# A change to a kernel

A Trainium2 kernel in Tile. Each change is traced through the code before it is run; then its result is given, and at the end why.

## The inputs

From the reference program:

~~~python
D_MODEL = 1024
BATCH = 1
SEQ = 1024
DEPTH = 1
CTX_LEN = 256
GRID_W = 64
RET_HEADS = 4
RET_DK = 128
RET_DV = 128
RET_QK = RET_HEADS * RET_DK
RET_V = RET_HEADS * RET_DV
DIFF_HEADS = 4
DIFF_HD = 64
DIFF_DV = 2 * DIFF_HD
DIFF_QK = DIFF_HEADS * 2 * DIFF_HD
DIFF_V = DIFF_HEADS * DIFF_DV
MIX_WIDTH = RET_V + DIFF_V
IN_COLS = 2 * RET_QK + 2 * RET_V + 2 * DIFF_QK + DIFF_V
D_FF = 2816
CONV_WIDTH = 3
CHUNK = 128
Q_BLOCK = 128
ROPE_BASE = 10000.0
EPS = 1e-6
GN_EPS = 1e-5
N_MOD = 6
kernel_name = "hybrid_retention_diffattn_dit_layer"
_drawn_inputs = setup_inputs
def setup_inputs(seed: int = 0) -> dict:
    key = jax.random.key(seed)
    ks = jax.random.split(key, 20)
    f32 = jnp.float32
    D = D_MODEL
    a = 5.0 + jnp.arange(RET_HEADS, dtype=f32)
    base_logit = jnp.log(2.0 ** a - 1.0)
    return {
        "x": jax.random.normal(ks[0], (BATCH, SEQ, D), f32),
        "c": jax.random.normal(ks[1], (BATCH, D), f32),
        "ctx": jax.random.normal(ks[2], (BATCH, CTX_LEN, D), f32),
        "c_ctx": jax.random.normal(ks[3], (D,), f32),
        "w_mod": jax.random.normal(ks[4], (DEPTH, D, N_MOD * D), f32) * (0.5 * D ** -0.5),
        "b_mod": jax.random.normal(ks[5], (DEPTH, N_MOD * D), f32) * 0.02,
        "norm1_g": 1.0 + 0.02 * jax.random.normal(ks[6], (DEPTH, D), f32),
        "w_in": jax.random.normal(ks[7], (DEPTH, D, IN_COLS), f32) * D ** -0.5,
        "ret_decay_logit": base_logit[None, None, :] + 0.1 * jax.random.normal(ks[8], (DEPTH, 2, RET_HEADS), f32),
        "ret_gn_g": 1.0 + 0.02 * jax.random.normal(ks[9], (DEPTH, 2, RET_V), f32),
        "diff_lambda": 0.1 * jax.random.normal(ks[10], (DEPTH, 4, DIFF_HD), f32),
        "diff_subln_g": 1.0 + 0.02 * jax.random.normal(ks[11], (DEPTH, DIFF_V), f32),
        "w_out": jax.random.normal(ks[12], (DEPTH, MIX_WIDTH, D), f32) * MIX_WIDTH ** -0.5,
        "norm2_g": 1.0 + 0.02 * jax.random.normal(ks[13], (DEPTH, D), f32),
        "w_up": jax.random.normal(ks[14], (DEPTH, D, 2 * D_FF), f32) * D ** -0.5,
        "conv_w": jax.random.normal(ks[15], (DEPTH, CONV_WIDTH, 2 * D_FF), f32) * CONV_WIDTH ** -0.5,
        "conv_b": 0.02 * jax.random.normal(ks[16], (DEPTH, 2 * D_FF), f32),
        "w_down": jax.random.normal(ks[17], (DEPTH, D_FF, D), f32) * D_FF ** -0.5,
        "final_g": 1.0 + 0.02 * jax.random.normal(ks[18], (D,), f32),
    }
def setup_inputs(seed=0):
    import zlib
    import numpy as np
    out = dict(_drawn_inputs(seed))
    spreads = {}
    factors = {'norm1_g': 6.214,
     'ret_gn_g': 8.0,
     'diff_lambda': 5.072,
     'diff_subln_g': 8.0,
     'norm2_g': 8.0,
     'conv_b': 8.0,
     'final_g': 2.903}
    for name, (base, spread) in spreads.items():
        noise = np.random.default_rng([zlib.crc32(name.encode()), seed]).standard_normal(out[name].shape)
        drawn = base * np.exp(spread * noise) if base else spread * noise
        out[name] = __import__('jax').numpy.asarray(drawn.astype(out[name].dtype))
    for name, factor in factors.items():
        out[name] = (out[name] * factor).astype(out[name].dtype)
    return out
~~~

## The kernel

This version passes the check below. Parts that the changes do not touch are left out, as marked.

~~~python
import itertools
from contextlib import ExitStack, nullcontext
import concourse.bass as bass
import concourse.tile as tile
from concourse import mybir
from concourse._compat import with_exitstack
F32 = mybir.dt.float32
F32R = mybir.dt.float32r
BF16 = mybir.dt.bfloat16
AF = mybir.ActivationFunctionType
ALU = mybir.AluOpType
AX = mybir.AxisListType
PSUM = bass.MemoryType.PSUM
DRAM = bass.MemoryType.DRAM
P = 128
D = 1024
KD = D // P
# ... lines 18 to 53 left out
OPS = dict(S="scores", M="least", E="exp", R="ratio", C="combine", T="turn", K="turned", V="values", O="out", Q="square", f="rstd", n="norm", Y="final", h="high", l="low")
# ... lines 55 to 63 left out
    ctxt: bass.AP,
    cols: bass.AP,
    rows: bass.AP,
    consts: bass.AP,
    rope: bass.AP,
    w_mod: bass.AP,
    w_mod2: bass.AP,
    w_in: bass.AP,
    w_out: bass.AP,
    w_up: bass.AP,
    w_down: bass.AP,
    out: bass.AP,
):
    nc = tc.nc
    mm = nc.tensor.matmul
    kp = ctx.enter_context(tc.tile_pool(name="kp", bufs=1))
    edge = ctx.enter_context(tc.tile_pool(name="edge", bufs=1, side="right"))
    dr = ctx.enter_context(tc.tile_pool(name="dr", bufs=1, space=DRAM))
    cl = kp.tile([P, NCOLS], F32, name="cl")
    nc.sync.dma_start(out=cl, in_=cols)
    def pad(pool, n):
        nc.vector.memset(pool.tile([P, n // 4], F32, name="pad", bufs=1), 0.0)
    pad(kp, 96)
    pad(edge, 224)
    ident = kp.tile([P, P], F32, name="ident")
    nc.sync.dma_start(out=ident, in_=consts[:, K_ID : K_ID + P])
    mhalf = kp.tile([P, 32], F32, name="mhalf")
    nc.vector.memset(mhalf, -0.5)
    ones = kp.tile([P, P], F32, name="ones")
    nc.vector.memset(ones, 1.0)
    def rsqrt(out_ap, in_ap, mul, eps, n):
        nc.vector.tensor_scalar(out=out_ap, in0=in_ap, scalar1=mul, scalar2=eps, op0=ALU.mult, op1=ALU.add)
        nc.gpsimd.tensor_tensor(out=out_ap, in0=out_ap, in1=mhalf[:, :n], op=ALU.pow)
    def in_order(start):
        last = {}
        for ins in nc.cur_bb.bb.instructions[start:]:
            if ins.engine not in FORCE:
                continue
            if ins.engine in last:
                tc.add_manual_dep(ins, last[ins.engine].name, mybir.DependencyInfo(mybir.DependencyClass.NoSync, mybir.DependencyReason.DATA), reason="order")
            last[ins.engine] = ins
    def passes(ps, lt, rt, first, last, more=False):
        lh, ll = lt
        rh, rl = rt
        mm(ps, lh, rh, start=first, stop=False, skip_group_check=more)
        mm(ps, lh, rl, start=False, stop=False, skip_group_check=more)
        mm(ps, ll, rh, start=False, stop=last, skip_group_check=more)
    rqk_d = [dr.tile([P, 2, L], F32, name=f"rqk{h}") for h in range(H)]
    kvg_d = [dr.tile([P, H, 3, 2, P], F32, name=f"kvg{g}") for g in range(NKT // 2)]
    g1_d = dr.tile([P, D], F32, name="g1d")
    g2_d = dr.tile([P, D], F32, name="g2d")
    dq_d = [dr.tile([64, 2, 2, L], F32, name=f"dq{h}") for h in range(H)]
    dk_d = [dr.tile([64, 2, 2, LK], F32, name=f"dk{h}") for h in range(H)]
    dv_d = dr.tile([LK, 512], F32, name="dvd")
    x1_d = [dr.tile([P, D], F32, name=f"x1d{t}") for t in range(NT)]
    M = NF // 2
    a_d = [[dr.tile([P, 2, 512], F32, name=f"ad{i}_{m}") for m in range(M)] for i in range(3)]
    a_d.append([dr.tile([P, 2, 512], F32, name=f"ad3_{m}") for m in range((M + 1) // 2)])
    yr_d = [dr.tile([P, 2, H, 512], F32, name=f"yrd{i}") for i in range(2)]
    m2 = kp.tile([P, 2, KD], F32, name="m2")
    nlam = kp.tile([P, 1], F32, name="nlam")
    subg = kp.tile([P, H], F32, name="subg")
    aload = ctx.enter_context(ExitStack())
    with ExitStack() as p1:
        pctx = p1.enter_context(ExitStack())
        first = ExitStack()
        xr = first.enter_context(tc.tile_pool(name="xr", bufs=1, side="right"))
        hp = p1.enter_context(tc.tile_pool(name="hp", bufs=1))
        psx = p1.enter_context(ExitStack())
        pst = psx.enter_context(tc.tile_pool(name="pst1", bufs=3, space=PSUM, side="right"))
        psl = p1.enter_context(ExitStack())
        ps_a = psl.enter_context(tc.tile_pool(name="psa1", bufs=2, space=PSUM))
        psbS = psx.enter_context(ExitStack())
        ps_b = psbS.enter_context(tc.tile_pool(name="psb1", bufs=3, space=PSUM))
        banks = dict(mm=itertools.cycle([ps_b] * 3 + [ps_a] * 2))
        def mm_tile(name):
            return next(banks["mm"]).tile([P, 512], F32, name=name, tag="mm")
        def tr_tile(shape, name):
            return next(banks["tr"]).tile(shape, F32, name=name, tag="tr")
        ev = p1.enter_context(tc.tile_pool(name="ev", bufs=2))
# ... lines 144 to 149 stand in the diff
        csil = hp.tile([P, KD, 2], F32, name="csil")
        nc.scalar.activation(csil.rearrange("p k t -> p (k t)"), cl[:, COL_C : COL_C + 16], AF.Silu)
        def split_slice(src, pool):
            raw = wr.tile([P, 2, 512], F32, name="raw")
            nc.sync.dma_start(out=raw, in_=src)
            whi = pool.tile([P, 2, 512], F32R, name="whi")
            wlo = pool.tile([P, 2, 512], F32R, name="wlo")
            nc.scalar.copy(whi, raw)
            nc.vector.tensor_tensor(out=wlo, in0=raw, in1=r32(whi), op=ALU.subtract)
            return whi, wlo
        def stream_parts(b):
            sl = []
            def more():
                kk = len(sl)
                sl.append(split_slice(w_in[b][:, 2 * kk : 2 * kk + 2, :], m2p if (b, kk) in ((5, 1), (2, 3)) else wp))
            def get(k, c0, c1):
                return tuple(t[:, k % 2, c0:c1] for t in sl[k // 2])
            return get, more
        def stream_block(b):
            get, more = stream_parts(b)
            for _ in range(KD // 2):
                more()
            return get
        rp = p1.enter_context(tc.tile_pool(name="rp", bufs=1))
        late = p1.enter_context(ExitStack())
        wr = late.enter_context(tc.tile_pool(name="wr", bufs=2))
        def lat_lhs(t, k):
            return tuple(hT[a][t // 4][:, k, (t % 4) * P : (t % 4 + 1) * P] for a in range(2))
        def ctx_lhs(t, k):
            return tuple(cT[a][:, k, t * P : (t + 1) * P] for a in range(2))
        def load_rope(kind):
            rtab = [rp.tile([P, 2, 512], F32, name=f"rtab{i}") for i in range(2)]
            for i in range(2):
                nc.sync.dma_start(out=rtab[i], in_=rope[:, kind, :, i * 512 : (i + 1) * 512])
            return rtab
        def load_kv(h, g, nm, s0):
            kv = rt.tile([P, 2, 2, P], F32, name=nm, bufs=3 + (s0 == 0))
            nc.sync.dma_start(out=kv, in_=kvg_d[g][:, h, s0 : s0 + 2])
            return kv
        def kvg_row(s):
            return lambda c: kvg_d[c // 2][:, :, s, c % 2, :]
        def dv_row(c):
            return dv_d[c * P : (c + 1) * P, :].rearrange("p (h e) -> p h e", h=H)
        class Pair:
            def __init__(self, n):
                self.h, self.g = divmod(n, NT // 2)
                self.qk = rt.tile([P, 2, 2, P], F32, name="qk")
                nc.sync.dma_start(out=self.qk, in_=rqk_d[self.h][:, :, 2 * self.g * P : (2 * self.g + 2) * P].rearrange("p i (s l) -> p i s l", s=2))
            def score(self):
                kv = load_kv(self.h, self.g + 1, "kvo", 1)
                self.v, self.sg = kv[:, 0], kv[:, 1]
                over = [P, 2, 2, P]
                self.qq = rt.tile(over, F32, name="qq")
                nc.gpsimd.tensor_tensor(out=self.qq, in0=self.qk[:, 0].unsqueeze(2).to_broadcast(over), in1=qd[:, self.h].unsqueeze(1).to_broadcast(over), op=ALU.mult)
                pc = tr_tile([P, 2, P], "pc2")
                for s in range(2):
                    mm(pc[:, s, :], self.qk[:, 1, s, :], self.qk[:, 0, s, :], start=True, stop=True)
                self.sc = rt.tile(over, F32, name="sc")
                nc.vector.tensor_tensor(out=self.sc, in0=pc.unsqueeze(2).to_broadcast(over), in1=dec[:, self.h].unsqueeze(1).to_broadcast(over), op=ALU.mult)
            def output(self, s):
                if s == 0:
                    self.po = tr_tile([P, 2, 2, P], "po")
                for d in range(2):
                    mm(self.po[:, s, d, :], self.sc[:, s, d, :], self.v[:, s, :], start=True, stop=False)
                    mm(self.po[:, s, d, :], self.qq[:, s, d, :], states_at[self.h][d][:, 2 * self.g + s, :], start=False, stop=True)
            def squares(self):
                self.o = rt.tile([P, 2, 2, P], F32, name="o")
                nc.scalar.copy(self.o, self.po)
                jk = rt.tile([P, P], BF16, name="jk")
                self.ss = rt.tile([P, 4], F32, name="ss")
                for i in range(4):
                    nc.scalar.activation(jk, self.o[:, i // 2, i % 2, :], AF.Square, accum_out=self.ss[:, i : i + 1])
                nc.scalar.activation(self.ss, self.ss, AF.Identity, bias=geps)
                nc.gpsimd.tensor_tensor(out=self.ss, in0=self.ss, in1=mhalf[:, :4], op=ALU.pow)
            def gate(self):
                for i in range(4):
                    o = self.o[:, i // 2, i % 2, :]
                    nc.vector.scalar_tensor_tensor(out=o, in0=o, scalar=self.ss[:, i : i + 1], in1=gn[:, i % 2, self.h * P : (self.h + 1) * P], op0=ALU.mult, op1=ALU.mult)
                self.y = rt.tile([P, 2, P], F32, name="y")
                nc.gpsimd.tensor_tensor(out=self.y, in0=self.o[:, :, 0, :], in1=self.o[:, :, 1, :], op=ALU.add)
# ... lines 230 to 240 left out
        def states(heads):
# ... lines 242 to 250 left out
            def scaled_keys(i):
                h, d = seq[i][:2]
                ks = rt.tile([P, 2, P], F32, name="ks")
                nc.scalar.activation(ks, kvs[i][:, 0], AF.Copy, scale=kd[:, h, d : d + 1])
# ... lines 255 to 258 left out
            for i, (h, d, g, cs) in enumerate(seq):
# ... lines 260 to 267 left out
                for c in cs:
                    mm(pu[:, c, :], ks[:, c, :], kv[:, 1, c, :], start=True, stop=True)
# ... lines 270 to 321 left out
        def natural(wget, lhs, tiles, finish):
            for t in tiles:
                pt = mm_tile("pn")
                for k in range(KD):
                    passes(pt, lhs(t, k), wget(k, 0, 512), k == 0, k == KD - 1)
                    tick()
                finish(t, pt)
        def store_to(dst, func=AF.Copy, scale=1.0, c0=0, center=False):
            def fin(t, pt):
                st = ev.tile([P, 4, P], F32, name="st")
                nc.scalar.activation(st.rearrange("p h e -> p (h e)"), pt, func, scale=scale)
# ... lines 333 to 345 left out
        def rotated(pt, dst, rtab, blk, scale, col0, h, hf):
            xa = ev.tile([P, 512], F32, name="xa")
            xb = ev.tile([P, 512], F32, name="xb")
            for q in (0, 64):
                nc.scalar.activation(xb[q : q + 64, :], pt[64 - q : P - q, :], AF.Copy, scale=scale)
            cs, sn = rtab[hf][:, 0, :], rtab[hf][:, 1, :]
            nc.vector.scalar_tensor_tensor(out=xa, in0=pt, scalar=scale, in1=cs, op0=ALU.mult, op1=ALU.mult)
# ... lines 353 to 368 left out
        def transposed(wget, dst, rtab, blk, scale, col0, order, nat=False):
            todo = None
            for h, hf in order:
                pt = mm_tile("pl")
                for k in range(KD):
                    passes(pt, wget(k, h * P, (h + 1) * P), tuple(hT[a][hf][:, k, :] for a in range(2)), k == 0, k == KD - 1)
# ... lines 375 to 377 left out
                xa = rotated(pt, dst, rtab, blk, scale, col0, h, hf)
# ... lines 379 to 403 left out
        def turned_sums(i, acc):
            if i in (0, 3):
                dst = g1_d if i == 0 else g2_d
                for n in range(2):
                    pg = pst.tile([P, 512], F32, name="pg", tag="tr")
                    mm(pg, ones, acc[:, n * 512 : (n + 1) * 512], start=True, stop=True)
                    st = ev.tile([P, 512], F32, name="st")
                    nc.scalar.copy(st, pg)
                    nc.sync.dma_start(out=dst[:, n * 512 : (n + 1) * 512], in_=st)
            else:
                pg = pst.tile([P, KD, 2], F32, name="pg2", tag="tr")
                for d in range(KD):
                    mm(pg[:, d, :], acc[:, d * P : (d + 1) * P], ones[:, 0:2], start=True, stop=True)
                if i == 1:
                    nc.vector.tensor_copy(m2[:, 0, :], pg[:, :, 0])
                else:
                    nc.vector.tensor_scalar(out=m2[:, 1, :], in0=pg[:, :, 0], scalar1=1.0, scalar2=None, op0=ALU.add)
                    nc.vector.tensor_tensor(out=m2[:, 1, :], in0=m2[:, 1, :], in1=cl[:, COL_N2 : COL_N2 + KD], op=ALU.mult)
        by_head = [(h, hf) for h in range(H) for hf in range(2)]
        m2c = p1.enter_context(ExitStack())
        with ExitStack() as p0:
            xp = p0.enter_context(tc.tile_pool(name="xp", bufs=1))
            cz = xp.tile([P, KD, 32], F32, name="cz")
            nc.gpsimd.memset(cz, 0.0)
            nc.vector.tensor_copy(cz[:, :, 0:2], csil)
            fold = xp.tile([P, 2], F32, name="fold")
            nc.vector.tensor_tensor(out=fold, in0=ident[:, 0:2], in1=ident[:, 32:34], op=ALU.add)
            for g in (64, 96):
                nc.vector.tensor_tensor(out=fold, in0=fold, in1=ident[:, g : g + 2], op=ALU.add)
            bsc = xp.tile([P, KD], F32, name="bsc", bufs=7)
            nc.vector.tensor_scalar(out=bsc, in0=cl[:, COL_BMOD + 8 : COL_BMOD + 16], scalar1=1.0, scalar2=None, op0=ALU.add)
            def mod_load(d, q):
                wt = xp.tile([P, 4, 2 * P], F32, name="wt", bufs=5)
                nc.sync.dma_start(out=wt, in_=w_mod[d][:, 4 * q : 4 * q + 4, :])
                wts[d, q] = wt
            def mod_part(d, q):
                wt = wts.pop((d, q))
                for g in range(4):
                    mm(mods[32 * g : 32 * g + 32, d % 2], cz[:, 4 * q + g, :], wt[:, g, :], start=(q == 0), stop=(q == 1))
            def mod_row(d):
                rws[d] = xp.tile([P, 2 * P], F32, name="rw", bufs=2)
                nc.scalar.copy(rws[d], mods[:, d % 2])
            def mod_sums(d):
                rw = rws.pop(d)
                pm = pst.tile([P, 2, 2], F32, name="pm", tag="tr")
                for j in range(2):
                    mm(pm[:, j, :], rw[:, j * P : (j + 1) * P], fold, start=True, stop=True)
                nc.vector.tensor_scalar(out=mcol[:, d, 1, :], in0=pm[:, 1, :], scalar1=bsc[:, d : d + 1], scalar2=cl[:, COL_N1 + d : COL_N1 + d + 1], op0=ALU.add, op1=ALU.mult)
                nc.vector.tensor_scalar(out=mcol[:, d, 0, :], in0=pm[:, 0, :], scalar1=cl[:, COL_BMOD + d : COL_BMOD + d + 1], scalar2=None, op0=ALU.add)
            def square(xt, col):
                sq = xp.tile([P, D], BF16, name="sq", bufs=1)
                nc.scalar.activation(sq, xt, AF.Square, accum_out=sm[:, col : col + 1])
            def power(col):
                rsqrt(sm[:, col : col + 1], sm[:, col : col + 1], 1.0 / D, EPS, 1)
            def scale(xt, col, c0=0, c1=D):
                nc.vector.tensor_scalar(out=xt[:, c0:c1], in0=xt[:, c0:c1], scalar1=sm[:, col : col + 1], scalar2=None, op0=ALU.mult)
            def modulate(tiles, d, who, hi, lo):
                n = len(tiles) * P
                pt = pst.tile([P, 512], F32, name="pt", tag="tr")
                for i, t in enumerate(tiles):
                    nc.tensor.transpose(pt[:, i * P : (i + 1) * P], t[:, d * P : (d + 1) * P], ident)
                sh = mcol[:, d, 0, who : who + 1]
                a = mcol[:, d, 1, who : who + 1]
                nc.scalar.activation(hi, pt[:, :n], AF.Identity, scale=a, bias=sh)
                tmp = xp.tile([P, 512], F32, name="tmp", bufs=2)
                nc.vector.tensor_scalar(out=tmp[:, :n], in0=pt[:, :n], scalar1=a, scalar2=sh, op0=ALU.mult, op1=ALU.add)
                eng = nc.gpsimd if d % 2 else nc.vector
                eng.tensor_tensor(out=lo, in0=tmp[:, :n], in1=r32(hi), op=ALU.subtract)
            mods, wts, rws = mm_tile("pr").rearrange("p (a b) -> p a b", a=2), {}, {}
            part = [mm_tile("pn") for _ in range(4)]
            sl, raws, xc = [], [], []
            xs1 = [xp.tile([P, D], F32, name=f"xs1_{t}") for t in range(4)]
            def wget(k, c0, c1):
                return tuple(t[:, k % 2, c0:c1] for t in sl[k // 2])
            def w_load(kk, n=1):
                raws.append(wr.tile([P, 2, 512], F32, name="raw"))
                for i in range(0, 2, 2 // n):
                    nc.sync.dma_start(out=raws[-1][:, i : i + 2 // n], in_=w_in[6][:, 2 * kk + i : 2 * kk + i + 2 // n, :])
            def w_split(i0=0, i1=2):
                if i0 == 0:
                    sl.append(tuple(wp.tile([P, 2, 512], F32R, name=nm) for nm in ("whi", "wlo")))
                hi, lo = (t[:, i0:i1] for t in sl[-1])
                raw = raws[len(sl) - 1][:, i0:i1]
# ... lines 487 to 510 stand in the diff
            mod_load(2, 0)
            turn_over(4)
            mod_part(0, 0)
            turn_over(10)
            square(xs0[0], 2)
            square(xs0[1], 3)
            power(2)
            power(3)
            scale(xs0[0], 2)
            square(xs0[2], 4)
            mod_part(0, 1)
            mod_load(2, 1)
            w_load(1)
            turn_over(2)
            mod_row(0)
            power(4)
            scale(xs0[1], 3)
            square(xs0[3], 5)
            mod_sums(0)
            turn_over(4)
            scale(xs0[2], 4)
            power(5)
            w_split(0, 1)
            scale(xs0[3], 5, 0, 2 * P)
            latents(0, 0)
            mod_part(1, 0)
            mod_part(1, 1)
            mod_row(1)
            mod_load(3, 0)
            mod_load(3, 1)
            scale(xs0[3], 5, 2 * P, D)
            w_split(1, 2)
            for k in range(KD):
                part_products((0, 1), k)
                if k == 0:
                    mod_sums(1)
                    latents(0, 1)
                if k < 2:
# ... lines 549 to 559 stand in the diff
                        mod_load(n, q)
                if k in (0, 2):
                    w_load(2 + k // 2)
                part_products((2, 3), k)
                if k + 2 < KD:
                    mod_sums(k + 2)
                    latents(0, k + 2)
                    if 0 < k < 5:
                        for q in range(2):
                            mod_part(k + 3, q)
                        mod_row(k + 3)
                if k in (0, 2, 4):
# ... lines 572 to 582 stand in the diff
                    cT.extend(cp.tile([P, KD, LC], F32R, name=f"cT{a}") for a in range(2))
# ... lines 584 to 605 stand in the diff
                if t == 4 and k in (3, 5):
                    i = (k - 3) // 2
                    square(xc[i], i)
                    power(i)
                if t == 4 and k in (5, 7):
                    i = (k - 5) // 2
                    scale(xc[i], i)
                if t == 5 and k % 2:
                    context(k - 1)
                    context(k)
            for t in (4, 5):
                pt = mm_tile("pn")
                for k in range(KD):
                    passes(pt, lat_lhs(t, k), wget(k, 0, 512), k == 0, k == KD - 1)
                    between(t, k)
                store(t, pt)
            in_order(begin)
        rc = late.enter_context(tc.tile_pool(name="rc", bufs=1))
        gn = rc.tile([P, 2, 512], F32, name="gn")
        lg = rc.tile([P, 8], F32, name="lg")
        dec = rc.tile([P, H, 2, P], F32, name="dec")
        qd = rc.tile([P, H, 2, P], F32, name="qd")
        kd = rc.tile([P, H, 2], F32, name="kd")
        cd = rc.tile([P, 8], F32, name="cd")
        geps = rc.tile([P, 1], F32, name="geps")
# ... lines 631 to 637 stand in the diff
        beside(modulations2(), 37 / 156)
        transposed(wg, dk_d, rtab, 32, 1.0, LC, by_head[:1])
        for h in range(H):
            pt = mm_tile("pc")
            for k in range(KD):
                passes(pt[:, :LC], wg(k, h * P, (h + 1) * P), tuple(cT[a][:, k, :] for a in range(2)), k == 0, k == KD - 1)
            split_store(pt[:, :LC], dk_d[h][:, :, :, 0:LC])
        transposed(wg, dk_d, rtab, 32, 1.0, LC, by_head[1:])
        with tc.tile_pool(name="rc0", bufs=1) as r0:
            lp = r0.tile([P, 4, 64], F32, name="lp")
            nc.sync.dma_start(out=lp.rearrange("p a b -> p (a b)"), in_=rows[0, R_LAM : R_LAM + 256].partition_broadcast(P))
            nc.sync.dma_start(out=lg, in_=rows[0, R_DEC : R_DEC + 8].partition_broadcast(P))
            mk = r0.tile([P, 2, P], F32, name="mk")
            for dst, c0, n in ((dec, K_REL, H * 2 * P), (qd, K_Q, H * 2 * P), (mk, K_M, 2 * P)):
                nc.sync.dma_start(out=dst, in_=consts[:, c0 : c0 + n].rearrange("p (h d l) -> p h d l", d=2, l=P) if dst is not mk else consts[:, c0 : c0 + n].rearrange("p (d l) -> p d l", d=2))
            nc.sync.dma_start(out=kd, in_=consts[:, K_K : K_K + 2 * H].rearrange("p (h d) -> p h d", d=2))
            nc.sync.dma_start(out=gn, in_=rows[0, R_GN : R_GN + 1024].rearrange("(d e) -> d e", d=2).partition_broadcast(P))
            lpm = r0.tile([P, 2, 64], F32, name="lpm")
            nc.vector.tensor_tensor(out=lpm, in0=lp[:, 0:4:2, :], in1=lp[:, 1:4:2, :], op=ALU.mult)
            ls = r0.tile([P, 2], F32, name="ls")
            nc.vector.tensor_reduce(out=ls, in_=lpm, axis=AX.X, op=ALU.add)
            nc.scalar.activation(ls, ls, AF.Exp)
            nc.vector.tensor_scalar(out=nlam, in0=ls[:, 1:2], scalar1=ls[:, 0:1], scalar2=LAMBDA_INIT, op0=ALU.subtract, op1=ALU.subtract)
            nc.vector.tensor_scalar(out=subg, in0=cl[:, COL_SUB : COL_SUB + H], scalar1=(1.0 - LAMBDA_INIT) * SQP, scalar2=None, op0=ALU.mult)
            ez = r0.tile([P, 8], F32, name="ez")
            zz = r0.tile([P, 8], F32, name="zz")
            z2 = r0.tile([P, 8], F32, name="z2")
            acc = r0.tile([P, 8], F32, name="acc")
            nc.vector.tensor_scalar(out=ez, in0=lg, scalar1=-1.0, scalar2=None, op0=ALU.mult)
            nc.vector.tensor_tensor(out=ez, in0=ez, in1=lg, op=ALU.min)
            nc.scalar.activation(ez, ez, AF.Exp)
            nc.vector.tensor_scalar(out=zz, in0=ez, scalar1=2.0, scalar2=None, op0=ALU.add)
            nc.vector.reciprocal(zz, zz)
            nc.vector.tensor_tensor(out=zz, in0=zz, in1=ez, op=ALU.mult)
            nc.vector.tensor_tensor(out=z2, in0=zz, in1=zz, op=ALU.mult)
            nc.vector.memset(acc, 1.0 / 19.0)
            for m in range(17, 0, -2):
                nc.vector.tensor_tensor(out=acc, in0=acc, in1=z2, op=ALU.mult)
                nc.vector.tensor_scalar(out=acc, in0=acc, scalar1=1.0 / m, scalar2=None, op0=ALU.add)
            nc.vector.tensor_tensor(out=acc, in0=acc, in1=zz, op=ALU.mult)
            nc.vector.tensor_scalar(out=lg, in0=lg, scalar1=0.0, scalar2=None, op0=ALU.min)
            nc.vector.scalar_tensor_tensor(out=lg, in0=acc, scalar=-2.0, in1=lg, op0=ALU.mult, op1=ALU.add)
            nc.vector.tensor_scalar(out=gn, in0=gn, scalar1=SQP, scalar2=None, op0=ALU.mult)
            nc.scalar.activation(cd, lg, AF.Exp, scale=float(P))
            for h in range(H):
                for d in range(2):
                    l1 = lg[:, d * H + h : d * H + h + 1]
                    nc.scalar.activation(dec[:, h, d, :], dec[:, h, d, :], AF.Exp, scale=l1)
                    nc.vector.tensor_tensor(out=dec[:, h, d, :], in0=dec[:, h, d, :], in1=mk[:, d, :], op=ALU.mult)
                    nc.scalar.activation(qd[:, h, d, :], qd[:, h, d, :], AF.Exp, scale=l1)
                    nc.scalar.activation(kd[:, h, d : d + 1], kd[:, h, d : d + 1], AF.Exp, scale=l1)
        wg = stream_block(2)
        natural(wg, ctx_lhs, range(NTC), store_to(kvg_row(1), center=True))
        natural(wg, lat_lhs, range(NT), store_to(kvg_row(1), c0=NTC, center=True))
        wg = stream_block(1)
        natural(wg, ctx_lhs, range(NTC), store_to(kvg_row(0), scale=RET_SCALE))
        beside(iter(()), 0.0)
        pctx.close()
        m2c.close()
        rtab = load_rope(0)
        rtx = p1.enter_context(ExitStack())
        rt = rtx.enter_context(tc.tile_pool(name="rt", bufs=2, side="right"))
        transposed(wg, [q[:, 1] for q in rqk_d], rtab, 64, RET_SCALE, 0, by_head, True)
        wg = stream_block(3)
        psbS.close()
        psb2 = psx.enter_context(ExitStack())
        tr2 = psb2.enter_context(tc.tile_pool(name="tr2", bufs=2, space=PSUM))
        mm2 = psb2.enter_context(tc.tile_pool(name="mm2", bufs=1, space=PSUM))
        banks.update(mm=itertools.cycle([ps_a, ps_a, mm2]), tr=itertools.cycle([pst] * 3 + [tr2] * 2))
        beside(states((0, 1)), 21 / 62, 0.7)
        natural(wg, lat_lhs, range(NT), store_to(kvg_row(2), func=AF.Silu, c0=NTC))
        wg = stream_block(0)
        beside(outputs(), 1.35, -18.0)
        transposed(wg, [q[:, 0] for q in rqk_d], rtab, 64, 1.0, 0, by_head)
        rtab = load_rope(1)
        wg = stream_block(4)
        transposed(wg, dq_d, rtab, 32, -DIFF_SCALE, 0, by_head[:-TAIL])
        beside(iter(()), 0.0)
        rtx.close()
        late.close()
        psx.close()
        banks["mm"] = itertools.repeat(ps_a)
# ... lines 720 to 724 left out
        class Unit:
# ... lines 726 to 731 left out
            def scores(self, m):
                self.pa[m] = pss[m].tile([P, 1536], F32, name="pA")
                qs = slice(self.qt % 4 * P, (self.qt % 4 + 1) * P)
                for c0, c1 in ((0, 512), (512, 1024), (1024, LK)):
                    for i in range(2):
                        mm(self.pa[m][:, c0:c1], self.q[:, m, i, qs], self.k[:, m, c0:c1], start=(i == 0), stop=(i == 1))
            def least(self, m):
                nc.vector.tensor_reduce(out=self.mt[:, m : m + 1], in_=self.pa[m][:, :LK], axis=AX.X, op=ALU.min)
            def exp(self, m):
                self.p[m] = alp.tile([P, LK], F32, name=f"p{m}")
                nc.scalar.activation(self.p[m], self.pa[m][:, :LK], AF.Exp, scale=-1.0, bias=self.mt[:, m : m + 1], accum_out=self.s[:, m : m + 1])
# ... lines 743 to 757 left out
            def values(self, g):
                if g == 0:
                    self.pv = psa.tile([P, P], F32, name="pv", tag="s", bufs=2)
                for c in range(4 * g, min(4 * g + 4, NKT)):
                    mm(self.pv, self.aT[:, c, :], self.v[:, c, :], start=(c == 0), stop=(c == NKT - 1))
# ... lines 763 to 765 left out
            def square(self):
                self.ss = at.tile([P, 1], F32, name="ssa")
                jk = at.tile([P, P], BF16, name="jka")
                nc.scalar.activation(jk, self.o, AF.Square, accum_out=self.ss)
                self.e = at.tile([P, 1], F32, name="e")
                nc.gpsimd.tensor_tensor(out=self.e, in0=self.s[:, 0:1], in1=self.s[:, 0:1], op=ALU.mult)
# ... lines 772 to 774 left out
            def norm(self):
                nc.scalar.activation(self.o, self.o, AF.Copy, scale=self.ss)
            def final(self):
                self.hi, self.lo = (yT[a][self.qt // 4][:, H + self.h, self.qt % 4 * P : (self.qt % 4 + 1) * P] for a in range(2))
                self.py = psa.tile([P, P], F32, name="pty", tag="s", bufs=2)
                nc.tensor.transpose(self.py, self.o, ident)
            def high(self):
                nc.scalar.activation(self.hi, self.py, AF.Copy, scale=self.gain)
            def low(self):
                nc.vector.scalar_tensor_tensor(out=self.lo, in0=self.py, scalar=self.gain, in1=r32(self.hi), op0=ALU.mult, op1=ALU.subtract)
# ... lines 785 to 817 left out
        transposed(wg, dq_d, rtab, 32, -DIFF_SCALE, 0, by_head[-TAIL:])
# ... lines 819 to 873 left out
    wop = ctx_r.enter_context(tc.tile_pool(name="wop", bufs=6, side="right"))
    psA = ctx_r.enter_context(tc.tile_pool(name="psA", bufs=4, space=PSUM))
    def split_op(src):
        hi = wop.tile([P, 4, P], F32R, name="whi")
        lo = wop.tile([P, 4, P], F32R, name="wlo")
        nc.scalar.copy(hi, src)
        nc.vector.tensor_tensor(out=lo, in0=src, in1=r32(hi), op=ALU.subtract)
        return hi, lo
# ... lines 882 to 885 left out
    def product(ps, op, tt, first):
        hi, lo = op
        for k in range(4):
            passes(ps, (hi[:, k, :], lo[:, k, :]), (tt[0][:, k, :], tt[1][:, k, :]), first and k == 0, k == 3, not first)
# ... lines 890 to 910 left out
    def turned(hf, d, raw, on_act):
# ... lines 912 to 914 left out
        if on_act:
            nc.scalar.activation(raw, pt, AF.Identity, scale=m2[:, 1, d : d + 1], bias=m2[:, 0, d : d + 1])
# ... lines 917 to 941 left out
    with ExitStack() as p3:
        ps = p3.enter_context(tc.tile_pool(name="ps3", bufs=2, space=PSUM))
        for n in range(2):
# ... lines 945 to 947 left out
            for t in range(NT):
                pt = ps.tile([P, 512], F32, name="po3", tag="mm")
                for k in range(KD):
                    passes(pt, tuple(yT[a][t // 4][:, k, t % 4 * P : (t % 4 + 1) * P] for a in range(2)), sl[k], k == 0, k == KD - 1)
# ... lines 952 to 1043 left out
    with ExitStack() as p4:
        up = p4.enter_context(tc.tile_pool(name="up", bufs=2, side="right", reuse_waits="tile"))
        def conv(u, idx):
            w = [cl[:, COL_CW + i * 44 + idx : COL_CW + i * 44 + idx + 1] for i in range(3)]
            t = up.tile([P, L], F32, name="tconv", bufs=4)
            nc.scalar.activation(t, u, AF.Identity, scale=w[1], bias=cl[:, COL_CB + idx : COL_CB + idx + 1])
# ... lines 1050 to 1055 left out
        def down_operands(j, g):
            m, odd = divmod(j, 2)
            lo, hi = g[:, :512], g[:, 512:]
            eng = nc.gpsimd if j >= NF - 2 else nc.sync
            eng.dma_start(out=a_d[0][m][:, odd, :], in_=lo)
            if not odd:
                s34 = up.tile([P, 2, 512], F32, name="s34", bufs=1)
                nc.vector.tensor_tensor(out=s34[:, 0, :], in0=lo, in1=hi, op=ALU.subtract)
                held.update(lo=lo, hi=hi, s34=s34)
                return
            eng.dma_start(out=a_d[3][m // 2][:, m % 2, :], in_=hi)
            s21 = up.tile([P, 2, 512], F32, name="s21", bufs=1)
            nc.vector.tensor_tensor(out=s21[:, 1, :], in0=held["hi"], in1=hi, op=ALU.add)
            nc.vector.tensor_tensor(out=s21[:, 0, :], in0=s21[:, 1, :], in1=held["lo"], op=ALU.subtract)
            eng.dma_start(out=a_d[1][m], in_=s21)
            nc.vector.tensor_tensor(out=held["s34"][:, 1, :], in0=lo, in1=s21[:, 0, :], op=ALU.subtract)
# ... lines 1072 to 1128 left out
        def split1(src):
            hi, lo = split_op(src.rearrange("p (a b) -> p a b", b=P))
            return flat(hi), flat(lo)
        def step(pd, a, b, first, last, more=False, ts=range(4)):
            for t in ts:
                passes(pd[t], tuple(g[:, t * P : (t + 1) * P] for g in a), b, first, last, more)
# ... lines 1135 to 1148 left out
    with ExitStack() as p5:
# ... lines 1150 to 1230 left out
        for m in range(M):
# ... lines 1232 to 1235 left out
            hi, lo = resident(F32R), resident(F32R)
            nc.scalar.copy(hi, W[m, 1, 0])
            less(lo, W[m, 1, 0], r32(hi))
            T4s.append((hi, lo))
# ... lines 1240 to 1256 left out
        for t in range(4):
# ... lines 1258 to 1262 left out
            nc.scalar.activation(acc[r][:, C:], acc[r][:, C:], AF.Copy, scale=sm4[:, r, 0:1])
            nc.sync.dma_start(out=out[r * P : (r + 1) * P, C:], in_=acc[r][:, C:])
            scaled(r, 0, C)
def shape_constants():
# ... lines 1267 to 1279 left out
    for kind, hd in ((0, 128), (1, 64)):
        nf = hd // 4
        inv = np.power(f(10000.0), -np.arange(nf, dtype=f) / f(nf)).astype(f)
# ... lines 1283 to 1333 left out
~~~

## The check

Each version is built for the chip and then run in the instruction-level simulator with its race detector on. The run must end, and the outputs must be finite and agree with the reference within bounds. A version can fail by a data race, a semaphore race, a deadlock, NaN or inf, wrong values, a read of memory that it has not written, or a refusal by the build. The simulator fills memory that was never written with NaN and refuses most reads of bytes that still belong to an earlier tile. Tile gives a tile its slot at its first write; tiles of one tag take their slots in the order in which the code first writes them, while other ready work may be reordered; a deadlock over slots is found when the kernel is built.

## Change 1, to the kernel above

~~~diff
--- before.py
+++ after.py
@@ -144,6 +144,8 @@
         wp = p1.enter_context(tc.tile_pool(name="wp", bufs=5))
         hT = [[hp.tile([P, KD, 512], F32R, name=f"hT{a}{i}") for i in range(2)] for a in range(2)]
         xs0 = [xr.tile([P, D], F32, name=f"xs{t}") for t in range(4)]
+        for t in range(4):
+            nc.scalar.dma_start(out=xs0[t], in_=x[t * P : (t + 1) * P, :])
         cT = []
         sm = hp.tile([P, 16], F32, name="sm")
         mcol = hp.tile([P, KD, 2, 2], F32, name="mcol")
@@ -487,24 +489,29 @@
                 nc.scalar.copy(hi, raw)
                 nc.vector.tensor_tensor(out=lo, in0=raw, in1=r32(hi), op=ALU.subtract)
             def load_row(t):
-                nc.sync.dma_start(out=xs0[t] if t < 4 else xs1[t - 4], in_=x[t * P : (t + 1) * P, :])
+                nc.sync.dma_start(out=xs1[t - 4], in_=x[t * P : (t + 1) * P, :])
             def latents(half, d):
                 modulate((xs0, xs1)[half], d, 0, hT[0][half][:, d, :], hT[1][half][:, d, :])
             def context(d):
                 modulate(xc, d, 1, cT[0][:, d, :], cT[1][:, d, :])
             def part_products(ts, k):
+                if k > 0:
+                    for t in ts:
+                        passes(part[t], lat_lhs(t, k), wget(k, 0, 512), False, k == KD - 1)
+                    return
+                hi, lo = wget(k, 0, 512)
                 for t in ts:
-                    passes(part[t], lat_lhs(t, k), wget(k, 0, 512), k == 0, k == KD - 1)
+                    mm(part[t], lat_lhs(t, k)[0], hi, start=True, stop=False)
+                    mm(part[t], lat_lhs(t, k)[0], lo, start=False, stop=False)
+                for t in ts:
+                    mm(part[t], lat_lhs(t, k)[1], hi, start=False, stop=False)
             def turn_over(n):
                 for _ in range(n):
                     mm(part[3][:, :P], ones, ones, start=True, stop=True)
             store = store_to(dv_row, c0=NTC)
             begin = len(nc.cur_bb.bb.instructions)
             mod_load(0, 0)
-            for t in range(3):
-                load_row(t)
             mod_load(0, 1)
-            load_row(3)
             w_load(0, 2)
             for q in range(2):
                 mod_load(1, q)
@@ -549,11 +556,14 @@
                     for q in range(2):
                         mod_part(k + 2, q)
                     mod_row(k + 2)
-                if k == 7:
-                    latents(1, 2)
-                    latents(1, 3)
-                if 1 < k < 6:
-                    load_row(k + 2)
+                if k == 5:
+                    scale(xs1[2], 8)
+                    scale(xs1[3], 9)
+                if k >= 6:
+                    latents(1, 4 * (k - 6))
+                    latents(1, 4 * (k - 6) + 1)
+                if 0 < k < 5:
+                    load_row(k + 3)
                 n = k + 4
                 if n < KD:
                     for q in range(2):
@@ -572,11 +582,16 @@
                     w_split()
                 if k == 3:
                     square(xs1[0], 6)
+                    square(xs1[1], 7)
                     power(6)
+                    power(7)
                 if k == 4:
-                    square(xs1[1], 7)
                     scale(xs1[0], 6)
-                    power(7)
+                    scale(xs1[1], 7)
+                    square(xs1[2], 8)
+                    square(xs1[3], 9)
+                    power(8)
+                    power(9)
                 if k == 5:
                     first.close()
                     cp = pctx.enter_context(tc.tile_pool(name="cp", bufs=1, side="right"))
@@ -584,22 +599,13 @@
                     for t in range(NTC):
                         xc.append(xp.tile([P, D], F32, name="xc", tag="wt", bufs=5))
                         nc.sync.dma_start(out=xc[t], in_=ctxt[t * P : (t + 1) * P, :])
-                    square(xs1[2], 8)
-                    scale(xs1[1], 7)
-                    power(8)
-                    square(xs1[3], 9)
-                    scale(xs1[2], 8)
-                    power(9)
-                    scale(xs1[3], 9)
                 if k >= 6:
-                    latents(1, 4 * (k - 6))
-                    latents(1, 4 * (k - 6) + 1)
+                    latents(1, 4 * (k - 6) + 2)
+                    latents(1, 4 * (k - 6) + 3)
+            rtab = load_rope(1)
             for t in range(2):
                 store(t, part[t])
             def between(t, k):
-                if (t, k) == (4, 0):
-                    latents(1, 6)
-                    latents(1, 7)
                 if (t, k) == (4, 1):
                     for i in (2, 3):
                         store(i, part[i])
@@ -631,7 +637,6 @@
         nc.vector.memset(geps, GN_EPS * P)
         m2p = m2c.enter_context(tc.tile_pool(name="m2p", bufs=1))
         pad(m2p, 128)
-        rtab = load_rope(1)
         natural(wget, lat_lhs, range(6, NT), store)
         natural(wget, ctx_lhs, range(NTC), store_to(dv_row))
         wg = stream_block(5)
~~~

### Trace

Step 1. The diff, hunk by hunk.
- Hunk 1: four loads of x rows 0..511 into `xs0[0..3]` (pool `xr`, right side), issued from `nc.scalar` before `begin`.
- Hunk 2: `load_row` keeps only the `xs1` target. At k = 0 `part_products` interleaves the three products of its tiles differently. The `load_row(0..3)` calls go.
- Hunk 3: at k = 5 two scales of `xs1[2]`, `xs1[3]` (columns 8, 9 of `sm`). At k = 6, 7 two `latents` calls come before the (2,3) products. `load_row(k + 3)` runs for k = 1..4.
- Hunk 4: squares and powers of columns 6..9 move to k = 3 and 4.
- Hunk 5: the squares, powers and scales of the old k = 5 block go. `latents(1, 4*(k-6)+2)` and `+3` follow. `load_rope(1)` moves up. `between` loses latents 6 and 7.
- Hunk 6: the old `load_rope(1)` goes.

Step 2. Are rows 0..3 all written, once, before the first read? `for t in range(4): nc.scalar.dma_start(out=xs0[t], in_=x[t * P : (t + 1) * P, :])` stands directly after the `xs0` list. The shape is [128, 1024] F32 on both sides. ACT is an HWDGE issuer in the Trainium skill's DMA page, and there is no cast. The first printed read is `square(xs0[0], 2)`, an ordinary tile read, so Tile puts the wait on that DMA's completion. The DMAs precede `begin`, so `in_order(begin)` adds no edge to them. They need no slot that another tile holds, since `xr` tiles have distinct names and this is their first use. Rows 0..3 are covered.

Step 3. Rows 4..7. `if 0 < k < 5: load_row(k + 3)` gives k=1 → `xs1[0]`, k=2 → `xs1[1]`, k=3 → `xs1[2]`, k=4 → `xs1[3]`. No index is negative and none is missing. The printed calls of `load_row` with t < 4 were the two removed ones, so `xs1[t - 4]` never wraps round to a wrong tile.

Step 4. Order of the statistics.
- k = 3: `square(xs1[0], 6)`, `square(xs1[1], 7)`, `power(6)`, `power(7)`. Their rows were loaded at k = 1, 2.
- k = 4: `scale(xs1[0], 6)`, `scale(xs1[1], 7)`, then squares of 2 and 3 and powers 8 and 9. Row 7's load stands earlier in the same trip.
- k = 5: `scale(xs1[2], 8)`, `scale(xs1[3], 9)`, before `part_products((2, 3), 5)`.
Each row is squared once, on raw data, and then scaled once. `sm` columns 6..9 are each written by `accum_out`, then by `power`, then read. `sq` has one slot, but its writers all sit on ACT in that order.

Step 5. Do the `latents(1, d)` calls cover d = 0..7? k = 6: 0, 1 before the products, then 2, 3. k = 7: 4, 5, then 6, 7. Eight calls, each d once. Every call transposes all four `xs1` tiles, and the last scale is at k = 5. `mcol[:, d]` is last written by `mod_sums(7)` at k + 2 = 7, so at k = 5, also before. The readers `lat_lhs(4, k)` and `lat_lhs(5, k)` begin after the loop. Dropping 6 and 7 from `between` therefore leaves `hT[..][1]` fully written.

Step 6. Is `xs0` still live when its pool closes? `first.close()` at k = 5 follows `latents(0, 7)` of the same trip, and no later line reads `xs0`. The `cT` tiles take that space; Tile makes their first writes wait for the `xs0` readers and writers, the ACT-issued DMAs among them. That closes the reuse.

Step 7. `part_products` at k = 0. For ts = (0,1): part[0] hh start, part[0] hl, part[1] hh start, part[1] hl, part[0] lh, part[1] lh. Could the start of part[1] clear part[0]'s bits? `banks["mm"]` yields `ps_b` three times, then `ps_a` twice: mods, part[0], part[1] in `ps_b` (bufs=3), part[2], part[3] in `ps_a` (bufs=2). A [P, 512] F32 tile is 2048 bytes, one bank, so all five are separate. By the PSUM page of the Trainium skill, `first_mm` clears only its own bank's bits. part[0]'s lh product thus accumulates onto hh + hl. `turn_over` wrote only `part[3][:, :P]` earlier, and the start on part[3] overwrites that. For k > 0, `passes(..., False, k == KD - 1)` continues and stops at k = 7. The sums hold the same three terms per k; for one tile the order hh, hl, lh is unchanged too.
Operands: `wget(0, 0, 512)` reads index 0 of `sl[0]`, split by `w_split(0, 1)`; `hT` d = 0 comes from `latents(0, 0)`. Both stand before the loop.

Step 8. PSUM `tr` slots. Two extra `modulate` calls at k = 6 sit ahead of the (2,3) products. `pst` has 3 slots and each `pt` is released by its ACT and DVE readers, which follow in program order and need nothing from PE later than the transposes. No cycle arises. The tiles for t = 4, 5 take `ps_b`: first the mods bank, last read by `mod_row(7)` at k = 4, then part[0]'s bank, whose `store(0, ...)` precedes the loop over t.

Step 9. Queue cycles. On SP the order is now `load_row(k+3)`, `mod_load(k+4, q)`, `w_load`. The `wt` ring holds 5: 16 mod tiles, then xc as the 17th and 18th, which need the 12th and 13th, (5,1) and (6,0), to be freed. `mod_part(5, ..)` runs at k = 2 and `mod_part(6, ..)` at k = 3, before the xc loads at k = 5. Rows into `xs1` need no slot. Power 8 on DVE and GpSimd waits for a square on ACT queued before it; no engine waits for something queued behind it.

Step 10. `load_rope(1)`. `rp` is opened before `late` and `xp`, and the tiles `rtab0`, `rtab1` have bufs=1. This is their first write, and no earlier tile of these tags exists, so the load waits for no slot. `transposed(wg, dk_d, rtab, ...)` still reads the returned list, under the same name; the next reassignment is `load_rope(0)`. Between the old and new place no printed line rebinds `rtab`. Pool `rp` holds the same 8 KiB as before, so no space is added.

Step 11. No fault is found. The riskiest new access is the k = 5..7 chain, scaled `xs1` into all eight `latents(1, d)`; `scale(xs1[3], 9)` at k = 5, after `power(9)` at k = 4, closes it. The interleaved starts at k = 0 are closed by one bank per `mm` tile. Left-out lines hold FORCE and other helpers, none altered. The forecast is that the version will pass.

Verdict before the run: it passes the check (chance of passing: 91 in 100).

### Result

The version passed the check.

## Why change 1 passed

A near version read memory that it had not written, or went out of bounds:

~~~text
RuntimeError: Attempt to read data for sbuf tensor xs1_3_210 (id: 32) accessed memory that's uninitialized
~~~

From that version to this one:

~~~diff
--- before.py
+++ after.py
@@ -563,6 +563,6 @@
                     latents(1, 4 * (k - 6))
                     latents(1, 4 * (k - 6) + 1)
-                if 1 < k < 6:
-                    load_row(k + 2)
+                if 0 < k < 5:
+                    load_row(k + 3)
                 n = k + 4
                 if n < KD:
@@ -603,4 +603,5 @@
                     latents(1, 4 * (k - 6) + 2)
                     latents(1, 4 * (k - 6) + 3)
+            rtab = load_rope(1)
             for t in range(2):
                 store(t, part[t])
@@ -637,5 +638,4 @@
         m2p = m2c.enter_context(tc.tile_pool(name="m2p", bufs=1))
         pad(m2p, 128)
-        rtab = load_rope(1)
         natural(wget, lat_lhs, range(6, NT), store)
         natural(wget, ctx_lhs, range(NTC), store_to(dv_row))
~~~

The easiest place to break is the row load of `xs1` against the squares that now run earlier. `square(xs1[2], 8)` and `square(xs1[3], 9)` stand in the `k == 4` block, so rows 6 and 7 must be written in the code before that point. `if 0 < k < 5: load_row(k + 3)` loads row 4 at k = 1, row 5 at k = 2, row 6 at k = 3 and row 7 at k = 4, and it stands above the squares within the trip. Each row therefore has a writer before its first reader, and Tile orders that read behind the DMA.

The near version had `if 1 < k < 6: load_row(k + 2)`, which gives rows 4 to 7 at k = 2 to 5. Rows 4, 5 and 6 still came in time. Row 7 was loaded at k = 5, one trip after `square(xs1[3], 9)`. The message names exactly `xs1_3_210` as uninitialized and no other tile.

The deciding rule: Tile orders conflicting accesses as the code writes them, and a read written before the first write of a tile gets no wait for it, so it meets unwritten memory. The rest closes in the code: `latents(1, d)` covers d = 0..7 once, after the scales at k = 5, and each of the five `mm` tiles has its own bank, so the interleaved starts at k = 0 clear no neighbour's bits.

On a chip. No chip run of this version is shown, and a pass in the simulator leaves that open.

The trace in hindsight. The forecast was right. Step 4 decided it, with the row numbers of step 3: "Row 7's load stands earlier in the same trip" as the squares at k = 4. The near version's error shows that this order was the real risk. Step 11 chose the same `xs1` chain, but named `scale(xs1[3], 9)` after `power(9)` as its closing line, where the load range is the tight one.

One slip in step 1: "squares and powers of columns 6..9 move to k = 3 and 4". Column 6 does not move; `square(xs1[0], 6)` and `power(6)` already stood at k = 3. The recounts of the `wt` ring, the `mm` banks and `mod_sums(7)` at k = 5 hold. The pass settles the slot and queue doubts of steps 8 to 10 for the build and simulator only.

To carry over. When statistics or other readers of a tile move to an earlier trip of an unrolled loop, tabulate for every row the trip of its load and the trip and position of its first read, the last row above all.
